# A change to a kernel

A Trainium2 kernel in raw Bass. Each change is traced through the code before it is run; then its result is given, and at the end why.

## The inputs

From the reference program:

~~~python
D_MODEL = 1024
BATCH = 1
SEQ = 512
DEPTH = 1
D_SSM = 512
SSM_GROUP = 16
N_SSM_GROUPS = D_SSM // SSM_GROUP
SSM_STATE = 64
D_ATTN = 512
HEAD_DIM = 64
N_HEADS = D_ATTN // HEAD_DIM
D_MIX = D_SSM + D_ATTN
D_IN = D_SSM + 3 * D_ATTN
MOBA_BLOCK = 256
MOBA_TOPK = 3
Q_CHUNK = 32
N_BUCKETS = 32
MAX_DISTANCE = 128
N_MEM = 256
X_HEADS = 4
X_HEAD_DIM = 128
D_X = X_HEADS * X_HEAD_DIM
D_FF = 2816
CONV_W = 3
EPS = 1e-6
NEG = -1e30
kernel_name = 'hybrid_s5_moba_memxattn_convffn'
~~~

The reference program's inputs, by name, type and shape:

~~~text
x: float32 [1, 512, 1024]
mem: float32 [1, 256, 1024]
norm_mix: float32 [1, 1024]
w_in: float32 [1, 1024, 2048]
attn_qn: float32 [1, 64]
attn_kn: float32 [1, 64]
ssm_lam_re: float32 [1, 32, 64]
ssm_lam_im: float32 [1, 32, 64]
ssm_log_step: float32 [1, 32]
ssm_b_re: float32 [1, 32, 64, 16]
ssm_b_im: float32 [1, 32, 64, 16]
ssm_c_re: float32 [1, 32, 16, 64]
ssm_c_im: float32 [1, 32, 16, 64]
ssm_d: float32 [1, 512]
ssm_w_glu: float32 [1, 512, 512]
ssm_b_glu: float32 [1, 512]
gnorm_ssm: float32 [1, 512]
gnorm_attn: float32 [1, 512]
w_out: float32 [1, 1024, 1024]
rel_bias: float32 [32, 8]
norm_xattn: float32 [1, 1024]
norm_mem: float32 [1, 1024]
x_wq: float32 [1, 1024, 512]
x_wkv: float32 [1, 1024, 1024]
x_wo: float32 [1, 512, 1024]
x_qn: float32 [1, 128]
x_kn: float32 [1, 128]
norm_ffn: float32 [1, 1024]
ffn_w_up: float32 [1, 1024, 5632]
ffn_conv_w: float32 [1, 3, 1, 5632]
ffn_conv_b: float32 [1, 5632]
ffn_w_down: float32 [1, 2816, 1024]
~~~

## The kernel

This version passes the check below. Parts that the changes do not touch are left out, as marked.

~~~python
import math
from contextlib import ExitStack
import numpy as np
import concourse.bass as bass
from concourse import mybir
T = 512
TT = T // 128
D = 1024
KD = D // 128
DS = 512
G, CG, NS = 32, 16, 64
GP = G // 2
H, HD = 8, 64
M = 256
MT = M // 128
# ... lines 16 to 19 left out
NEG = -1e30
NB, MAXD = 32, 128
L = 8
NC = T // L
QG = 8
NQ = G // QG
QP = QG // 2
# ... lines 27 to 36 left out
U_SSM, U_Q, U_K, U_V, U_MK, U_MV = 0, 4, 8, 12, 16, 20
# ... lines 38 to 61 left out
def bias_rows(rel_bias):
    own = np.arange(128)[:, None] + 128 - np.arange(256)[None, :]
    table = np.concatenate([rel_bias, np.full((1, H), NEG, np.float32)])
    rows = np.array([[bucket(d) if d >= 0 else NB for d in r] for r in own])
    return table[rows].transpose(0, 2, 1).reshape(128, H * 256)
def layer(nc, A, out):
    f32, f32r = mybir.dt.float32, mybir.dt.float32r
    ALU, ACT, AX = mybir.AluOpType, mybir.ActivationFunctionType, mybir.AxisListType
    scr_u = nc.dram_tensor("scr_u", (DS, L, NC), f32).ap()
# ... lines 71 to 73 left out
    with ctx:
        def sb(name, shape, dt=f32):
            return ctx.enter_context(nc.sbuf_tensor(name, shape, dt))
        def sem(name):
            return ctx.enter_context(nc.semaphore(name))
# ... lines 79 to 90 left out
        pw = sb("pw", [128, 2, GP, L + 1])
# ... lines 92 to 98 left out
        bc = sb("bc", [128, 3, GP, CG])
        ps = sb("ps", [128, GP, L + 1])
# ... lines 101 to 113 left out
        ca = region(R0, 2, 2, QP * (L + 1) * CG)
# ... lines 115 to 117 left out
        zb = region(R0 + 7424, 2, QP, NC)
        dtmp = region(R0 + 7936, 4, QP, NC)
        ptmp = region(R0 + 8960, 2, 576)
        yb = region(R0 + 10112, 512)
        bmat = region(R0 + 10112, 2, GP, CG)
        yst = region(R0 + 10624, 512)
        cmat = region(R0 + 11136, 3, GP, CG)
        bb = region(R0 + 11904, 2, GP, CG)
        ptb = region(R0, 4, 512)
        yrow = region(R0 + 2048, TT, 512)
        mkrow = region(R0 + 4096, MT, 512)
# ... lines 129 to 134 left out
        uT = region(R1, NQ, T)
        xv = region(R1, MT, 512)
# ... lines 137 to 142 left out
        xbc = qk[:, 2, :]
        x3row = region(R1 + 4096, 2, D)
        vrow = region(R1 + 4096, TT, 512)
        mrow = region(R1 + 4096, 2048)
        R2 = R1 + 6144
        w1p = [region(at, 2, 512) for at in (R0 + 2304, R2 + 2048, R2 + 3072, R0 + 2304)]
        turn_at = [region(at, GP, NC) for at in (R0 + 1152, R2)]
        qT = region(R2, 4, T)
        kT = region(R2 + 2048, 4, T)
        head_sq = {"q": pbuf, "k": kT}
        xr = region(R2, TT, D)
        cv = region(R2, 4, T)
        memT = mrow.rearrange("p (k t) -> p k t", k=KD)
        memr = region(R2 + 2048, MT, D)
# ... lines 157 to 162 stand in the diff
        par_in, gain_in = sem("par_in"), sem("gain_in")
        c_in, b_in = sem("c_in"), sem("b_in")
        bias_in, far_ok = sem("bias_in"), sem("far_ok")
        su0_out, su_out, u0_in, u_in = sem("su0_out"), sem("su_out"), sem("u0_in"), sem("u_in")
        t_in = [sem(f"t_in{q}") for q in range(NQ)]
        sy_out = [sem(f"sy_out{q}") for q in range(NQ)]
        y_in = [sem(f"y_in{q}") for q in range(NQ)]
        h_in, gffn_in = sem("h_in"), sem("gffn_in")
        out_done = sem("out_done")
        ident_ok, zero_ok, ones_ok = sem("ident_ok"), sem("zero_ok"), sem("ones_ok")
        half_ok, sums_ok = sem("half_ok"), sem("sums_ok")
        gq_ready = sem("gq_ready")
# ... lines 175 to 185 left out
        sq_done = sem("sq_done")
# ... lines 187 to 189 left out
        xr_ready, x2r_ready = sem("xr_ready"), sem("x2r_ready")
# ... lines 191 to 193 left out
        den_ready, turn_ready, ph_ready = sem("den_ready"), sem("turn_ready"), sem("ph_ready")
        w1p_ready, ca_ready = sem("w1p_ready"), sem("ca_ready")
# ... lines 196 to 212 left out
        def plan():
            use(4, "xb")
# ... lines 215 to 222 left out
            for q in range(NQ):
# ... lines 224 to 227 left out
                use(6, f"ye{q}"); use(7, f"yo{q}")
# ... lines 229 to 265 left out
        DONE = {U_SSM + 3: "u3"}
        DONE.update({U_Q + 3: "q3", U_K + 3: "k3", U_V + 3: "v3", U_MK + 3: "mk1", U_MV + 3: "mv1",
# ... lines 268 to 283 left out
        def read(eng, name, r=0):
            bank, n = uses[name]
            eng.wait_ge(bank_full[bank], r + (n + 1))
            return pb[bank]
        def drained(ins, name):
            ins.then_inc(bank_free[uses[name][0]], 1)
        def after_drain(eng, name, r=0):
            bank, n = uses[name]
            eng.wait_ge(bank_free[bank], r + (n + 1))
# ... lines 293 to 299 left out
        def pt_evac(eng, copy, s):
# ... lines 301 to 309 left out
            if s != SS_AT:
                drained(ins, f"pt{s}")
            return p
        def xp_evac(eng, copy, s):
# ... lines 314 to 319 left out
            drained(copy(ptb[:, s % 2, 0:M], read(eng, f"xp{s}")[:, 0:M]), f"xp{s}")
        def to_tokens(a):
            return a.rearrange("p (k i) -> p i k", i=L)
# ... lines 323 to 330 left out
        def chunk_src(c, r=0):
            u = 2 * c
            if u < U_MK:
                p, j = (u - U_Q) // 4, (u - U_Q) // 2 % 2
# ... lines 335 to 367 left out
        def load_chunk(eng, c, r=0):
# ... lines 369 to 372 left out
            eng.dma_start(raw[:, c % 2, :].rearrange("p (k n) -> p k n", k=src.shape[1]), src)\
# ... lines 374 to 380 left out
        def split_hi(act, u, r=0):
# ... lines 382 to 385 left out
            if g is None:
                ins = nc.scalar.activation(w_unit(u, 0), raw_unit(u), ACT.Copy)
            else:
                for k in range(2):
                    ins = nc.scalar.activation(w_unit(u, 0)[:, k, :], raw_unit(u)[:, k, :], ACT.Copy,
                                               scale=gcol[:, g + k:g + k + 1])
            ins.then_inc(hi_done, 1)
        def split_lo(dve, u, r=0):
            dve.wait_ge(hi_done, r * 4 + (u + 1))
            g = unit_gain(u)
            if g is None:
                ins = nc.vector.tensor_tensor(w_unit(u, 1), raw_unit(u), w_unit(u, 0).bitcast(f32), ALU.subtract)
            else:
                for k in range(2):
                    ins = nc.vector.scalar_tensor_tensor(
                        out=w_unit(u, 1)[:, k, :], in0=raw_unit(u)[:, k, :], scalar=gcol[:, g + k:g + k + 1],
                        in1=w_unit(u, 0)[:, k, :].bitcast(f32), op0=ALU.mult, op1=ALU.subtract)
            ins.then_inc(lo_done, 1)
        def mm3(ps, lh, ll, rh, rl_, first, last):
            nc.tensor.matmul(ps, lh, rh, start=first, stop=False)
            nc.tensor.matmul(ps, lh, rl_, start=False, stop=False)
            return nc.tensor.matmul(ps, ll, rh, start=False, stop=last)
# ... lines 408 to 450 left out
        EV = [("x", TT, D), ("mem", MT, D), ("q", TT * H, HD), ("k", TT * H, HD), ("mk", MT * XH, XD),
# ... lines 452 to 470 left out
        def row_square(act, event, t, row):
            if n_sq[0] > 0:
                act.wait_ge(sq_done, n_sq[0])
# ... lines 474 to 476 left out
            nc.scalar.activation(to[:, 0:row.shape[1]], row, ACT.Square, accum_out=sq[:, c:c + 1])\
                .then_inc(sq_done, 1)
        block = ctx.enter_context(nc.Block())
        @block.sync
        def _(sync):
# ... lines 482 to 490 left out
            sync.dma_start(first[:, :], A["first"]).then_inc(par_in, 16)
            for i in range(len(PIECES)):
                piece_load(i)
            sync.dma_start(bmat.rearrange("p i a c -> p (i a c)"), A["ssm_b"]).then_inc(b_in, 16)
            for t in range(TT):
                x_load(t)
            load_chunk(sync, 2)
            sync.dma_start(cmat[:, 0:2].rearrange("p i a c -> p (i a c)"), A["ssm_c"]).then_inc(c_in, 16)
            load_chunk(sync, 3)
            sync.dma_start(cols[:, :], A["cols"]).then_inc(gain_in, 16)
            sync.wait_ge(sq_done, TT)
# ... lines 502 to 508 stand in the diff
                v = scr_u.rearrange("(g c) i k -> i c g k", c=CG)
                for d in range(L):
                    sync.dma_start(ub[d * CG:(d + 1) * CG, groups, :], v[L - 1 - d][:, groups, :]).then_inc(done, 16)
            def t_load(q):
                after_drain(sync, f"ka{q}")
                after_drain(sync, f"kb{q}")
                if q == 0:
                    sync.wait_ge(zero_ok, 1)
                else:
                    read(sync, f"yo{q - 1}")
                for d in range(L):
                    sync.dma_start(toep[d * CG:(d + 1) * CG, :, (L - 1 - d) * CG:],
                                   kt[0:CG, :, 0:(d + 1) * CG]).then_inc(t_in[q], 16)
            def y_write(q):
                after_drain(sync, f"yo{q}")
                sync.dma_start(scr_y[q].rearrange("p g k -> p (g k)"), yb).then_inc(sy_out[q], 16)
            def y_back(q):
# ... lines 526 to 528 left out
                v = scr_y[q].rearrange("(j c) g k -> g c j k", c=CG)
                for g in range(QG):
                    sync.dma_start(yst[g * CG:(g + 1) * CG, :].rearrange("p (j k) -> p j k", j=L), v[g])\
# ... lines 532 to 560 left out
            for c in range(14, U_UP // 2):
                load_chunk(sync, c)
                if c == U_XQ // 2 + 1:
                    sync.wait_ge(logit_ready, TT * H)
                    sync.dma_start(gffn, A["norm_ffn"].to_broadcast([128, D])).then_inc(gffn_in, 16)
# ... lines 566 to 610 left out
        def _(pool):
            n_step = [0]
            def link(ins):
                n_step[0] += 1
                ins.then_inc(pool_step, 1)
                pool.wait_ge(pool_step, n_step[0])
            def mul(o, a, b):
                return nc.gpsimd.tensor_tensor(o, a, b, ALU.mult)
            def cmul(o_re, o_im, a_re, a_im, b_re, b_im, t1, t2):
                mul(t1, a_re, b_re)
                link(mul(t2, a_im, b_im))
                link(nc.gpsimd.tensor_tensor(o_re, t1, t2, ALU.subtract))
                mul(t1, a_re, b_im)
                link(mul(t2, a_im, b_re))
                return nc.gpsimd.tensor_tensor(o_im, t1, t2, ALU.add)
# ... lines 626 to 630 left out
            nc.gpsimd.memset(pw[:, 0, :, 0:1], 1.0)
            link(nc.gpsimd.memset(pw[:, 1, :, 0:1], 0.0))
            def view(t, *dims):
                n = int(np.prod(dims))
                names = "abcd"[:len(dims)]
                return t[:, 0:n].rearrange(f"p ({' '.join(names)}) -> p {' '.join(names)}",
                                           **{k: d for k, d in zip(names, dims)})
            def sub(o, a, b):
                return nc.gpsimd.tensor_tensor(o, a, b, ALU.subtract)
# ... lines 640 to 642 left out
            ab_re, ab_im, a_im = pw[:, 0, :, 1], pw[:, 1, :, 1], lam[:, GP:2 * GP]
            pool.wait_ge(lre_ready, 1)
            pool.wait_ge(stp_ready, 1)
            mul(c(3), c(11), c(2)).then_inc(sa_ready, 1)
            link(mul(c(4), a_im, c(2)))
            link(ts(c(13), c(4), 1 / (2 * math.pi), MAGIC, ALU.mult, ALU.add))
# ... lines 649 to 657 left out
            link(mul(c(9), c(10), c(10)))
            link(ts(c(9), c(9), -2.0, 1.0, ALU.mult, ALU.add))
            mul(ab_re, c(5), c(9))
            mul(ab_im, c(5), c(8)).then_inc(ab_ready, 1)
            pool.wait_ge(ab_ready, 1)
            link(sub(c(14), ab_re, ones[:, 0:1].to_broadcast([128, GP])))
            mul(c(15), c(14), c(11))
            mul(c(16), ab_im, a_im)
            mul(c(17), ab_im, c(11))
            link(mul(c(18), c(14), a_im))
            nc.gpsimd.tensor_tensor(c(15), c(15), c(16), ALU.add)
            link(sub(c(17), c(17), c(18)))
            pool.wait_ge(den_ready, 1)
            mul(c(0), c(15), c(12))
            link(mul(c(1), c(17), c(12)))
            pool.wait_ge(b_in, 16)
            t1, t2 = view(ptmp[:, 0, :], GP, CG), view(ptmp[:, 1, :], GP, CG)
            fb = [sp[:, i, :].unsqueeze(2).to_broadcast([128, GP, CG]) for i in (0, 1)]
            link(cmul(bb[:, 0], bb[:, 1], fb[0], fb[1], bmat[:, 0], bmat[:, 1], t1, t2))
            nc.gpsimd.memset(mhalf[:, :], -0.5).then_inc(half_ok, 1)
            nc.gpsimd.tensor_tensor(bc[:, 0], bb[:, 0], bb[:, 1], ALU.add).then_inc(sums_ok, 1)
            sub(bc[:, 1], bb[:, 1], bb[:, 0]).then_inc(sums_ok, 1)
            pool.wait_ge(half_ok, 1)
            def pow_event(i):
                name, w, _ = EV[i]
                pool.wait_ge(ms_ready, i + 1)
# ... lines 684 to 729 stand in the diff
                pool.wait_ge(gelu_ready, q + 1)
                link(nc.gpsimd.tensor_copy(xs[:, 0, 4 + q, :], yT[:, q, :]))
                nc.gpsimd.tensor_tensor(xs[:, 1, 4 + q, :], yT[:, q, :], xs[:, 0, 4 + q, :].bitcast(f32), ALU.subtract)\
                    .then_inc(glu_in, 1)
            def add(o, a, b):
                return nc.gpsimd.tensor_tensor(o, a, b, ALU.add)
            after_drain(pool, f"vi{NQ - 1}")
            nc.gpsimd.tensor_copy(bias[:, :, 0:256], far.unsqueeze(2).to_broadcast([128, H, 256])).then_inc(far_ok, 1)
            for q in range(3):
                glu_input(q)
            pow_event(EVN["mk"])
            pool.wait_ge(zz_ready, NQ)
            nc.gpsimd.tensor_scalar_mul(sg[:, 2, :], uT[:, 3, :], 0.5).then_inc(half_ready, 1)
            glu_input(3)
            def factor_rows(t):
                pool.wait_ge(rl_ready, t + 1)
                nc.gpsimd.tensor_copy(yrow[:, t, :].rearrange("p (h n) -> p h n", h=H),
                                      rl[:, H * t:H * t + H].unsqueeze(2).to_broadcast([128, H, HD]))                    .then_inc(rlrow_ready, 1)
            def y_sum(n):
                pool.wait_ge(ysq_ready, n + 1)
                return add(sg[:, 0, :], sg[:, 0, :], sg[:, n, :])
            def attention_sum(t):
                pool.wait_ge(yasq_ready, t + 1)
                add(yasum[:, t, :], yasq[:, 0, :], yasq[:, 1, :])
                link(add(yasq[:, 2, :], yasq[:, 2, :], yasq[:, 3, :]))
                add(yasum[:, t, :], yasum[:, t, :], yasq[:, 2, :]).then_inc(yasum_ready, 1)
            def output_low(i):
                u = U_XO + i
                pool.wait_ge(hi_done, u + 1)
                nc.gpsimd.tensor_tensor(w_unit(u, 1), raw_unit(u), w_unit(u, 0).bitcast(f32), ALU.subtract)\
# ... lines 760 to 778 left out
            def hidden_sums(i):
# ... lines 780 to 783 left out
                link(add(a21, a21, a22))
# ... lines 785 to 789 left out
        def _(act):
            n_step = [0]
            def link(ins):
                n_step[0] += 1
                ins.then_inc(act_step, 1)
                act.wait_ge(act_step, n_step[0])
            def A_(o, i, f, **k):
                return nc.scalar.activation(o, i, f, **k)
# ... lines 798 to 802 left out
            def piece_hi(i):
                k, n = PIECES[i]
                def w_hi():
                    act.wait_ge(piece_in[i], 32 if i else 16)
                    A_(piece_w(0, k, n), piece_raw(k, n), ACT.Copy).then_inc(k_hi if k + n - 1 in (0, 2) else hi_done, 1)
# ... lines 808 to 811 left out
                for d in range(k, k + n):
                    ins = A_(xs[:, 0, d, :], xt[:, d, :], ACT.Copy, scale=nmix[:, d:d + 1])
# ... lines 814 to 823 left out
            A_(sp[:, 6, :], sp[:, 3, :], ACT.Exp, scale=float(L)).then_inc(mag_ready, 1)
            for i in range(4):
                piece_hi(i)
            act.wait_ge(ang_ready, 1)
            A_(sp[:, 8, :], sp[:, 7, :], ACT.Sin)
            A_(sp[:, 10, :], sp[:, 7, :], ACT.Sin, scale=0.5).then_inc(sin_ready, 1)
            piece_hi(4)
            piece_hi(5)
            for t in range(TT):
                x_square(t)
            split_hi(act, U_Q)
# ... lines 835 to 840 stand in the diff
            for t in range(MT):
                row_square(act, "mem", t, memr[:, t, :])
            act.wait_ge(gain_in, 16)
            c = COL["attn_qn"]
            A_(gq[:, :], gcol[:, c:c + 1], ACT.Copy, scale=HD ** -0.5).then_inc(gq_ready, 1)
            def evac(name, dst, src=lambda p: p[:, :]):
                drained(A_(dst, src(read(act, name)), ACT.Copy), name)
            def weights_in(q):
                if q >= 2:
                    read(act, f"vi{q - 2}")
                evac(f"w1r{q}", w1[:, q % 2, 0, :])
                evac(f"w1i{q}", w1[:, q % 2, 1, :])
            def kernels_in(q):
                if q >= 1:
                    act.wait_ge(t_in[q - 1], 16 * L)
                for b, n in enumerate("ab"):
                    p = read(act, f"k{n}{q}")
                    for a in range(QP):
                        last = A_(kt[0:CG, 2 * a + b, :], p[32 * a:32 * a + CG, 0:128], ACT.Copy)
                    drained(last, f"k{n}{q}")
            def y_out(q):
                if q >= 1:
                    act.wait_ge(sy_out[q - 1], 16)
                for b, n in enumerate("eo"):
                    drained(A_(yb.rearrange("p (a b k) -> p a b k", b=2, k=NC)[:, :, b, :],
                               read(act, f"y{n}{q}")[:, 0:QP * NC].rearrange("p (a k) -> p a k", a=QP), ACT.Copy),
                            f"y{n}{q}")
            def rows(name, dst, tiles=range(TT)):
                for t in tiles:
                    c = EVC["x"] + t
                    p = read(act, f"{name}{t}")
                    ins = A_(dst[:, t, :], p[:, :], ACT.Copy, scale=rs[:, c:c + 1])
                    if name in head_sq:
                        ins = A_(head_sq[name][:, t, :], p[:, :], ACT.Square, scale=rs[:, c:c + 1])
                    drained(ins, f"{name}{t}")
            def m_hi(i):
                if i == 0:
                    act.wait_ge(memt_in, 16)
                for k in (2 * i, 2 * i + 1):
                    c = COL["norm_mem"] + k
                    A_(bs[:, 0, k * M:(k + 1) * M], memT[:, k, :], ACT.Copy, scale=gcol[:, c:c + 1]).then_inc(act_hi, 1)
            def qt_evac(t):
                p = read(act, f"qt{t}")[:, :].rearrange("p (a b) -> p a b", a=4)
                drained(A_(qT[:, :, t * 128:(t + 1) * 128], p, ACT.Copy, scale=gq[:, 0:1]), f"qt{t}")
            def kt_evac(t):
                c = COL["attn_kn"]
                drained(A_(kT[:, :, t * 128:(t + 1) * 128], read(act, f"kt{t}")[:, :].rearrange("p (a b) -> p a b", a=4),
                           ACT.Copy, scale=gcol[:, c:c + 1]), f"kt{t}")
            def gelu(q):
                act.wait_ge(zz_ready, q + 1)
                A_(to_tokens(yT[:, q, :]), uT[:, q, :].rearrange("p (i k) -> p i k", i=L), ACT.Gelu_apprx_tanh)\
                    .then_inc(gelu_ready, 1)
            split_hi(act, 7)
            load_chunk(act, 4)
            weights_in(0)
            split_hi(act, 8)
            act.wait_ge(turn_ready, 1)
            A_(ph[:, 1], turn_at[1], ACT.Sin, scale=-2 * math.pi)
            A_(ph[:, 0], turn_at[0], ACT.Sin, scale=-2 * math.pi, bias=quart[:, 0:1]).then_inc(ph_ready, 1)
# ... lines 900 to 906 stand in the diff
            split_hi(act, 11)
            load_chunk(act, 6)
            y_out(0)
            weights_in(1)
            kernels_in(1)
            split_hi(act, 12)
            load_chunk(act, 7)
            act.wait_ge(gq_ready, 1)
            qt_evac(0)
            split_hi(act, 13)
            for t in range(1, TT):
# ... lines 918 to 946 left out
            def mem_rows(name, dst, t):
                c = EVC["mem"] + t
                drained(A_(dst[:, t, :], read(act, f"{name}{t}")[:, :], ACT.Copy, scale=rs[:, c:c + 1]), f"{name}{t}")
            def tile_hi(name, dst):
                A_(dst, read(act, name)[:, :].rearrange("p (a n) -> p a n", a=4), ACT.Copy).then_inc(act_hi, 1)
# ... lines 952 to 957 left out
            def ya_hi(t):
                after_drain(act, f"pv{t}")
                A_(xs[:, 0, 4:8, t * 128:(t + 1) * 128], yrow[:, t, :].rearrange("p (a n) -> p a n", a=4), ACT.Copy)\
                    .then_inc(act_hi, 1)
            def factors_in(t):
                drained(A_(yrow[:, t, :], read(act, f"rl{t}")[:, :], ACT.Copy), f"rl{t}")
            def kx_in(i):
                drained(A_(kxT[:, 2 * i:2 * i + 2, :].rearrange("p h m -> p (h m)"), read(act, f"kx{i}")[:, :],
                           ACT.Copy, scale=gcol[:, COL["x_kn"]:COL["x_kn"] + 1]), f"kx{i}")
            def probabilities(s):
# ... lines 968 to 972 left out
                drained(A_(pbuf[:, s % 4, 0:n], p[:, 0:n], ACT.Exp, scale=-1.0, bias=nmx[:, s:s + 1],
# ... lines 974 to 979 left out
            for s in range(TT * H):
                if s % 2 == 1:
                    pt_evac(act, lambda o, i: A_(o, i, ACT.Copy), s - 1)
# ... lines 983 to 987 left out
                if s in GLU_AT:
# ... lines 989 to 991 left out
                    drained(A_(sg[:, m, :], read(act, f"z{m}")[:, :], ACT.Tanh, scale=0.5, bias=hbglu[:, m:m + 1]), f"z{m}")
                if s - 2 in GLU_AT:
# ... lines 994 to 996 left out
                    A_(xs[:, 0, c, :], yT[:, c, :], ACT.Copy, scale=gcol[:, g:g + 1]).then_inc(act_hi, 1)
# ... lines 998 to 1000 left out
                if s == 4:
                    act.wait_ge(zz_ready, NQ)
                    A_(sg[:, 3, :], uT[:, 3, :], ACT.Square).then_inc(cube_sq, 1)
# ... lines 1004 to 1037 left out
            def qx_rows(t):
                c = EVC["x2"] + t
                p = read(act, f"qx{t}")
                A_(qk[:, t, :], p[:, :], ACT.Copy, scale=rs[:, c:c + 1])
                if t >= 2:
                    act.wait_ge(ms_ready, EVN[f"qx{t - 2}"] + 1)
                drained(A_(sqr_x[:, t % 2, :], p[:, :], ACT.Square, scale=rs[:, c:c + 1]), f"qx{t}")
# ... lines 1045 to 1048 left out
            def x_probabilities(s):
# ... lines 1050 to 1056 left out
                link(A_(nmx[:, 48 + s:49 + s], nmx[:, 32 + s:33 + s], ACT.Copy, scale=rs[:, c:c + 1]))
                drained(A_(pbuf[:, s % 2, 0:M], p[:, 0:M], ACT.Exp, scale=rs[:, c:c + 1], bias=nmx[:, 48 + s:49 + s],
                           accum_out=lsum[:, 32 + s:33 + s]), f"xs{s}")
            x_probabilities(0)
            for s in range(TT * XH):
                if s % 2 == 1:
                    xp_evac(act, lambda o, i: A_(o, i, ACT.Copy), s - 1)
# ... lines 1064 to 1099 left out
            def down_hi(g):
                act.wait_ge(down_in[g % 3], landed(g))
                for n, (x, w, src) in enumerate(w_pieces(g)):
                    if g >= 2:
                        slot_used(act, g - 2, x + w - 1)
                    A_(w_block(g, 0)[:, x * 512:(x + w) * 512], src, ACT.Copy).then_inc(dw_hi, 1)
            def hidden_hi(g):
# ... lines 1107 to 1112 left out
                for x, w, src in h_pieces(g):
                    ins = A_(h_block(g, 0)[:, x * 256:(x + w) * 256], src, ACT.Copy)
# ... lines 1115 to 1125 left out
        def _(dve):
            n_step, n_hi = [0], [0]
            def link(ins):
                n_step[0] += 1
                ins.then_inc(dve_step, 1)
                dve.wait_ge(dve_step, n_step[0])
            V = nc.vector
            def tt(o, a, b, op):
                return V.tensor_tensor(o, a, b, op)
# ... lines 1135 to 1138 left out
            def lo_of(src, hi, lo, g=1.0):
                n_hi[0] += 1
                dve.wait_ge(act_hi, n_hi[0])
                return stt(lo, src, g, hi.bitcast(f32), ALU.mult, ALU.subtract)
            def mean_sq(name):
                n, eps = EV[EVN[name]][2], 4 * EPS if name == "ss" else EPS
                ts(ev(ms, name), ev(sq, name), 1.0 / n, eps, ALU.mult, ALU.add).then_inc(ms_ready, 1)
            def root(name, ready=None):
# ... lines 1147 to 1154 left out
                link(ts(t, t, -0.5, 1.5, ALU.mult, ALU.add))
# ... lines 1156 to 1175 left out
            def head_rows(name, src, tiles, heads, width):
                root(name)
                for t in tiles:
                    c = EVC[name] + (t - tiles[0]) * heads
                    v = src[:, t, :].rearrange("p (h n) -> p h n", h=heads)
                    tt(v, v, rs[:, c:c + heads].unsqueeze(2).to_broadcast([128, heads, width]), ALU.mult)\
# ... lines 1182 to 1185 left out
            one = ones[:, 0:1].to_broadcast([128, NC])
            V.tensor_tensor_scan(kidx[:, :], one, one, -1.0, ALU.mult, ALU.add)
            c = lambda i: sp[:, i, :]
            def piece_lo(i):
                k, n = PIECES[i]
                def w_lo():
# ... lines 1192 to 1195 left out
                    ins = tt(piece_w(1, k, n), piece_raw(k, n), piece_w(0, k, n).bitcast(f32), ALU.subtract)
# ... lines 1197 to 1203 left out
                for d in range(k, k + n):
                    ins = stt(xs[:, 1, d, :], xt[:, d, :], nmix[:, d:d + 1], xs[:, 0, d, :].bitcast(f32),
                              ALU.mult, ALU.subtract)
# ... lines 1207 to 1210 left out
            def turn_step():
                link(V.tensor_scalar_mul(c(19), c(7), L / (2 * math.pi)))
                link(V.tensor_scalar_add(c(20), c(19), MAGIC))
                link(stt(c(20), c(20), MAGIC, c(19), ALU.subtract, ALU.subtract))
                link(V.tensor_scalar_add(c(21), c(20), 96.0))
                link(V.tensor_scalar_sub(c(21), c(21), 96.0))
                link(tt(c(22), c(20), c(21), ALU.subtract))
            shape = [128, GP, NC]
            steps = kidx[:, :].unsqueeze(1).to_broadcast(shape)
            ta, tb, tc = turn_at[0], turn_at[1], ph[:, 0]
            def turns(step):
                if step == 0:
                    tt(ta, c(21).unsqueeze(2).to_broadcast(shape), steps, ALU.mult)
                    link(tt(tb, c(22).unsqueeze(2).to_broadcast(shape), steps, ALU.mult))
                if step == 1:
                    link(tt(tc, ta, tb, ALU.add))
                    link(V.tensor_scalar_add(tc, tc, MAGIC))
                if step == 2:
                    link(stt(tc, tc, MAGIC, ta, ALU.subtract, ALU.subtract))
                    link(tt(tb, tb, tc, ALU.subtract))
# ... lines 1231 to 1240 left out
            link(tt(c(12), c(12), c(23), ALU.add))
# ... lines 1242 to 1247 left out
            for m in (1, 2, 4):
                t = [turn_at[0][:, :, i * 4:i * 4 + m] for i in range(4)]
                b = [pw[:, i, :, m:m + 1].to_broadcast([128, GP, m]) for i in range(2)]
                a = [pw[:, i, :, 1:1 + m] for i in range(2)]
                tt(t[0], a[0], b[0], ALU.mult)
                tt(t[1], a[1], b[1], ALU.mult)
                tt(t[2], a[0], b[1], ALU.mult)
                link(tt(t[3], a[1], b[0], ALU.mult))
                tt(pw[:, 0, :, m + 1:2 * m + 1], t[0], t[1], ALU.subtract)
                last = tt(pw[:, 1, :, m + 1:2 * m + 1], t[2], t[3], ALU.add)
                if m < 4:
                    link(last)
                else:
                    last.then_inc(pw_ready, 1)
            dve.wait_ge(sq_done, TT)
            mean_sq("x")
            dve.wait_ge(pw_ready, 1)
# ... lines 1265 to 1283 stand in the diff
            mean_sq("mem")
            split_lo(dve, 8)
            def m_lo(i):
                if i == 0:
                    dve.wait_ge(memt_in, 16)
                for k in (2 * i, 2 * i + 1):
                    cc, at = COL["norm_mem"] + k, slice(k * M, (k + 1) * M)
                    lo_of(memT[:, k, :], bs[:, 0, at], bs[:, 1, at], gcol[:, cc:cc + 1])
            def scan(q):
                if q == 0:
                    dve.wait_ge(ph_ready, 1)
                else:
                    after_drain(dve, f"vi{q - 1}")
                    read(dve, f"yo{q - 1}")
                co, si = (ph[:, i, q * QP:(q + 1) * QP, :] for i in range(2))
                n = QP * NC
                def quad(bank, half):
                    return bank[:, half * n:(half + 1) * n].rearrange("p (g k) -> p g k", g=QP)
                br, bi = read(dve, f"vr{q}"), read(dve, f"vi{q}")
                r0, r1, i0, i1 = quad(br, 0), quad(br, 1), quad(bi, 0), quad(bi, 1)
                tt(r1, r0, co, ALU.mult)
                tt(dtmp[:, 0], i0, si, ALU.mult)
                tt(dtmp[:, 1], r0, si, ALU.mult)
                link(tt(i0, i0, co, ALU.mult))
                tt(r1, r1, dtmp[:, 0], ALU.add)
                link(tt(i0, i0, dtmp[:, 1], ALU.subtract))
                for g in range(QP):
                    decay = sp[:, 6, q * QP + g:q * QP + g + 1].to_broadcast([128, NC])
                    V.tensor_tensor_scan(i1[:, g, :], decay, r1[:, g, :], 0.0, ALU.mult, ALU.add)
                    last = V.tensor_tensor_scan(r0[:, g, :], decay, i0[:, g, :], 0.0, ALU.mult, ALU.add)
                link(last)
                tt(r1, i1, co, ALU.mult)
                tt(dtmp[:, 2], r0, si, ALU.mult)
                tt(dtmp[:, 3], r0, co, ALU.mult)
                link(tt(i1, i1, si, ALU.mult))
                drained(tt(zb[:, 0], r1, dtmp[:, 2], ALU.subtract), f"vr{q}")
                drained(tt(zb[:, 1], i1, dtmp[:, 3], ALU.add), f"vi{q}")
            def skip_in(q):
                dve.wait_ge(y_in[q], 16 * QG)
                g = gcol[:, COL["ssm_d"] + q:COL["ssm_d"] + q + 1]
                stt(uT[:, q, :], uT[:, q, :], g, yst, ALU.mult, ALU.add).then_inc(zz_ready, 1)
            def transposed(pre, dst, gain, scale, tiles=range(TT)):
                for t in tiles:
# ... lines 1327 to 1340 stand in the diff
            root("mem", mem_ready)
            split_lo(dve, 13)
            skip_in(0)
            head_event("k", qk, (0, 1), H, "k", False)
# ... lines 1345 to 1350 stand in the diff
            split_lo(dve, 16)
            head_rows("k", qk, range(TT), H, HD)
            skip_in(1)
            split_lo(dve, 17)
            split_lo(dve, 18)
            scan(3)
            split_lo(dve, 19)
            skip_in(2)
            split_lo(dve, 20)
            dve.wait_ge(bias_in, 16)
            dve.wait_ge(far_ok, 1)
            def normalise(bank, l0, heads, width, t):
                p = read(dve, bank)
                link(V.reciprocal(rl[:, 0:heads], lsum[:, l0:l0 + heads]))
                drained(tt(yrow[:, t, :].rearrange("p (h n) -> p h n", h=heads),
                           p[:, :].rearrange("p (h n) -> p h n", h=heads),
                           rl[:, 0:heads].unsqueeze(2).to_broadcast([128, heads, width]), ALU.mult), bank)
                after_drain(dve, bank)
            def tile_lo(name, hi, lo, last=True):
                ins = lo_of(read(dve, name)[:, :].rearrange("p (a n) -> p a n", a=4), hi, lo)
                drained(ins, name)
            def ya_scale(t):
                p = read(dve, f"pv{t}")
                after_drain(dve, f"rl{t}")
                drained(tt(yrow[:, t, :], p[:, :], yrow[:, t, :], ALU.mult), f"pv{t}")
# ... lines 1376 to 1382 left out
            def residual(name, t, half, factor=1.0):
                o = hres[:, t, half * 512:(half + 1) * 512]
                drained(stt(o, read(dve, name)[:, :], factor, o, ALU.mult, ALU.add), name)
            def g_residual(n):
                residual(f"g{n // 2}{n % 2}", n // 2, n % 2, rs[:, EVC["ss"] + n // 2:EVC["ss"] + n // 2 + 1])
            def logits(s):
                h, n = s % H, (s // H + 1) * 128
                p = read(dve, f"sc{s}")
                V.tensor_tensor_reduce(out=p[:, 0:n], in0=p[:, 0:n], in1=bias[:, h, 512 - n:512], scale=-1.0,
                                       scalar=3.0e38, op0=ALU.add, op1=ALU.min,
# ... lines 1393 to 1396 left out
            for s in range(TT * H):
# ... lines 1398 to 1404 left out
                if s == SS_AT:
                    drained(V.tensor_copy(ev(sq, "ss"), p[:, 384:384 + TT]), f"pt{SS_AT}")
# ... lines 1407 to 1414 left out
                if s == 5:
                    dve.wait_ge(cube_sq, 1)
                    stt(sg[:, 3, :], sg[:, 3, :], 1.0 / GELU_B, uT[:, 3, :], ALU.add, ALU.mult).then_inc(cube_ready, 1)
# ... lines 1418 to 1420 left out
                    by_step = lambda a: a.rearrange("p (i k) -> p i k", i=L)
                    stt(to_tokens(yT[:, 3, :]), by_step(sg[:, 3, :]), 1.0, by_step(sg[:, 2, :]), ALU.add, ALU.mult)\
                        .then_inc(gelu_ready, 1)
                if s in (MK_ROWS_AT, MK_ROWS_AT + 1):
                    t = s - MK_ROWS_AT
                    head_event("mk", mkrow, [t], XH, "mk", t == MT - 1)
                if s == MK_ROWS_AT + 6:
                    head_rows("mk", mkrow, range(MT), XH, XD)
# ... lines 1429 to 1434 left out
                if s - 1 in GLU_AT:
                    m = GLU_AT.index(s - 1)
                    after_drain(dve, f"z{m}")
                    stt(yT[:, m, :], sg[:, m, :], 1.0, yT[:, m, :], ALU.add, ALU.mult).then_inc(y2_ready, 1)
# ... lines 1439 to 1457 left out
            drained(V.tensor_copy(ev(sq, "ya"), p[:, 0:TT]), "sa")
# ... lines 1459 to 1479 left out
            dve.wait_ge(sq_done, TT + MT + TT)
# ... lines 1481 to 1495 left out
            def x3_mean(t):
                dve.wait_ge(sq_done, 2 * TT + MT + t + 1)
# ... lines 1498 to 1557 left out
            def weight_sums(i):
                b11, b12, b21, b22 = (stage[:, n, :] for n in range(4))
                dve.wait_ge(stage_in, 16 * (i + 1))
                link(tt(b11, b12, b11, ALU.subtract))
                tt(b12, b22, b12, ALU.subtract)
                link(tt(b22, b22, b11, ALU.subtract))
                tt(b21, b22, b21, ALU.subtract).then_inc(t_ready, 1)
            def up_round(i, last=False):
                for j in range(4):
# ... lines 1567 to 1572 left out
                    link(stt(o[:, 1:], p[:, 0:T - 1], tap[1], o[:, 1:], ALU.mult, ALU.add))
                    drained(stt(o[:, 2:], p[:, 0:T - 2], tap[0], o[:, 2:], ALU.mult, ALU.add), f"f{j}")
# ... lines 1575 to 1583 left out
            def down_lo(g):
                for n, (x, w, src) in enumerate(w_pieces(g)):
                    at = slice(x * 512, (x + w) * 512)
                    dve.wait_ge(dw_hi, pieces_before(g) + n + 1)
                    tt(w_block(g, 1)[:, at], src, w_block(g, 0)[:, at].bitcast(f32), ALU.subtract).then_inc(dw_lo, 1)
            def hidden_lo(g):
                dve.wait_ge(h_hi, g + 1)
                for x, w, src in h_pieces(g):
                    at = slice(x * 256, (x + w) * 256)
                    ins = tt(h_block(g, 1)[:, at], src, h_block(g, 0)[:, at].bitcast(f32), ALU.subtract)
                ins.then_inc(h_lo, 1)
            def to_output(name, i, j, t, op=ALU.add):
                o = hres[:, 2 * i + t, j * 512:(j + 1) * 512]
                return tt(o, o, read(dve, name)[:, :], op)
            def product_out(x, t):
# ... lines 1599 to 1603 left out
                drained(ins, f"e{x}{t}")
# ... lines 1605 to 1635 left out
            for t in range(2):
                to_output(f"d2{t}", 1, 0, t, ALU.subtract).then_inc(res_ready, 1)
        @block.tensor
        def _(pe):
            def mm(o, l, r, start=True, stop=True):
                return nc.tensor.matmul(o, l, r, start=start, stop=stop)
            def tr(o, i):
                return nc.tensor.transpose(o, i, ident[0:i.shape[0], 0:i.shape[0]])
# ... lines 1644 to 1664 left out
            def proj_tile(u, u0, pre, t):
                rows_tile(u, u0, 4, x_tile, t, TT, f"{pre}{t}")
            def proj(u, u0, pre):
                for t in range(TT):
                    proj_tile(u, u0, pre, t)
            def mk_tile(n):
                rows_tile(U_MK + n // MT, U_MK, 4, m_tile, n % MT, MT, f"mk{n % MT}")
            def mv_tile(n):
                rows_tile(U_MV + n // MT, U_MV, 4, m_tile, n % MT, MT, f"mv{n % MT}")
            pe.wait_ge(ident_ok, 1)
            def token_factors(name, event):
                p = fill(pe, name)
                for t in range(TT):
                    cc = EVC[event] + t
                    last = tr(p[:, t * 128:(t + 1) * 128], rs[:, cc:cc + 1].to_broadcast([128, 128]))
                filled(last, name)
# ... lines 1681 to 1687 left out
            for i, (k0, n) in enumerate(PIECES):
                if i == 0:
                    pe.wait_ge(u_hi, 1)
                    pe.wait_ge(k_hi, 1)
                    for m in range(4):
                        fill(pe, f"u{m}")
                        u_pass(m, 0, 0)
                pe.wait_ge(u_lo, i + 1)
                for k in range(k0, k0 + n):
                    for m in range(4):
                        for a in range(1 if k == 0 else 0, 3):
# ... lines 1699 to 1707 stand in the diff
            def weights_in(q):
                pe.wait_ge(w1p_ready, q + 1)
                for i, n in enumerate("ri"):
                    p = fill(pe, f"w1{n}{q}")
                    for g in range(QP):
                        last = tr(p[:, g * 128:(g + 1) * 128], w1p[q][:, i, g * 128:(g + 1) * 128])
                    filled(last, f"w1{n}{q}")
            def kernels_in(q):
                pe.wait_ge(ca_ready, q + 1)
                p = [fill(pe, f"k{n}{q}") for n in "ab"]
                for part in range(2):
                    for a in range(QP):
                        at = slice(a * (L + 1) * CG, a * (L + 1) * CG + L * CG)
                        for b in range(2):
                            rows = slice(b * NS, (b + 1) * NS)
                            last = mm(p[b][32 * a:32 * a + CG, 0:128], bb[rows, part, q * QP + a, :],
                                      ca[rows, q % 2, part, at], part == 0, part == 1)
                            if a == QP - 1 and part == 1:
                                filled(last, f"k{'ab'[b]}{q}")
            def states_in(q):
                pe.wait_ge(u_in if q else u0_in, 16 * L)
# ... lines 1729 to 1738 left out
            def outputs(q):
                pe.wait_ge(t_in[q], 16 * L)
# ... lines 1741 to 1743 left out
                for a in range(QP):
# ... lines 1745 to 1749 left out
                for a in range(QP):
                    at = (a * (L + 1) + 1) * CG
                    for part in range(2):
                        for c in range(2):
                            half = slice(c * 64, c * 64 + 64)
                            for b in range(2):
                                rows = slice(b * NS, (b + 1) * NS)
                                last = mm(p[b][half, a * NC + 1:(a + 1) * NC],
                                          ca[rows, q % 2, part, at + c * 64:at + c * 64 + 64],
                                          zb[rows, part, a, 0:NC - 1], False, a == QP - 1 and part == 1)
                                if a == QP - 1 and part == 1 and c == 1:
# ... lines 1761 to 1767 left out
            proj(5, U_Q, "q")
            weights_in(0)
            for t in range(TT):
                proj_tile(6, U_Q, "q", t)
# ... lines 1772 to 1775 left out
            proj(7, U_Q, "q")
            proj(8, U_K, "k")
# ... lines 1778 to 1780 left out
            for t in range(TT):
                proj_tile(9, U_K, "k", t)
                if t == 0:
                    states_in(1)
            for t in range(TT):
                head_transposes("qt", 0, qk, t)
                proj_tile(10, U_K, "k", t)
            outputs(1)
            proj(11, U_K, "k")
            weights_in(2)
            kernels_in(2)
            for t in range(TT):
                proj_tile(12, U_V, "v", t)
                if t == 0:
                    states_in(2)
            for t in range(TT):
                proj_tile(13, U_V, "v", t)
            for t in range(TT):
                proj_tile(14, U_V, "v", t)
# ... lines 1800 to 1802 left out
            for t in range(TT):
                proj_tile(15, U_V, "v", t)
# ... lines 1805 to 1850 left out
            def x_values(s):
# ... lines 1852 to 1854 left out
                for a in range(MT):
                    last = mm(p[:, h * XD:(h + 1) * XD], ptb[:, s % 2, a * 128:(a + 1) * 128],
                              xv[:, a, h * XD:(h + 1) * XD], a == 0, a == MT - 1)
# ... lines 1858 to 1861 left out
            NMK = 2 * TT + MT
# ... lines 1863 to 1893 left out
            def kx_transposes(i):
                pe.wait_ge(xn_ready, NMK)
                p = fill(pe, f"kx{i}")
                for h in range(2):
                    for t in range(MT):
# ... lines 1899 to 2007 left out
            for s in range(TT * XH):
# ... lines 2009 to 2020 left out
                prob_transposes("xp", "xs", s, MT, 2)
# ... lines 2022 to 2072 left out
            def down_phase(pre, g0, products):
                for g in range(g0, g0 + NP - 2):
                    for x in range(products):
                        for t in range(2):
                            p = fill(pe, f"{pre}{x}{t}") if g == g0 else pb[E_BANK[x][t]]
                            ins = down_product(g, x, t, p, g == g0, False)
                        ins.then_inc(down_used, 1)
                for x in range(products):
                    for t in range(2):
                        down_product(g0 + NP - 2, x, t, pb[E_BANK[x][t]], False, False)
                        filled(down_product(g0 + NP - 1, x, t, pb[E_BANK[x][t]], False, True), f"{pre}{x}{t}")
# ... lines 2084 to 2089 left out
def group_pairs(a, order):
    return a.reshape((GP, 2) + a.shape[1:]).transpose(order).reshape(128, -1)
# ... lines 2092 to 2108 left out
def kernel(**inputs):
# ... lines 2110 to 2114 left out
    for name, a in [(name, inputs[name]) for name in INPUTS] + list(laid_out(inputs).items()):
        a = np.ascontiguousarray(a)
        arrays[f"in_{name}"] = a
        aps[name] = nc.dram_tensor(f"in_{name}", a.shape, mybir.dt.from_np(a.dtype), kind="ExternalInput").ap()
# ... lines 2119 to 2122 left out
~~~

## The check

Each version is built for the chip and then run in the instruction-level simulator with its race detector on. The run must end, and the outputs must be finite and agree with the reference within bounds. A version can fail by a data race, a semaphore race, a deadlock, NaN or inf, wrong values, a read of memory that it has not written, or a refusal by the build. The simulator fills memory that was never written with NaN and refuses most reads of bytes that still belong to an earlier tile.

## Change 1, to the kernel above

~~~diff
--- before.py
+++ after.py
@@ -157,6 +157,7 @@
         pb = [ctx.enter_context(nc.psum_tensor(f"pb{i}", [128, 512], f32)) for i in range(8)]
         raw_in = [sem("raw_in0"), sem("raw_in1")]
         piece_in = [sem(f"piece_in{i}") for i in range(len(PIECES))]
+        u_ready = sem("u_ready")
         k_hi, u_hi, u_lo, x0_in = sem("k_hi"), sem("u_hi"), sem("u_lo"), sem("x0_in")
         x_in = [sem(f"x_in{t}") for t in range(TT)]
         mem_in, memt_in = sem("mem_in"), sem("memt_in")
@@ -502,7 +503,7 @@
             for t in range(MT):
                 sync.dma_start(memr[:, t, :], A["mem"][0, t * 128:(t + 1) * 128, :]).then_inc(mem_in, 16)
             def u_write(q):
-                after_drain(sync, f"u{q}")
+                sync.wait_ge(u_ready, q + 1)
                 sync.dma_start(scr_u[q * 128:(q + 1) * 128].rearrange("p i k -> p (i k)"), uT[:, q, :])\
                     .then_inc(su_out if q else su0_out, 16)
             def u_read(groups, done):
@@ -684,46 +685,11 @@
                 nc.gpsimd.tensor_tensor(ev(rs, name), ev(ms, name), mhalf[:, 0:w], ALU.pow).then_inc(pow_ready, 1)
             pow_event(EVN["x"])
             pool.wait_ge(pw_ready, 1)
-            def table(q, n, v, v_sum, v_dif, o, sign):
-                g0 = q * QP
-                shape = [128, QP, n, CG]
-                t1, t2 = view(ptmp[:, 0, :], QP, n, CG), view(ptmp[:, 1, :], QP, n, CG)
-                by_power = [a[:, g0:g0 + QP, 0:n].unsqueeze(3).to_broadcast(shape) for a in (ps, pw[:, 0], pw[:, 1])]
-                re, dif, both = (a[:, g0:g0 + QP, :].unsqueeze(2).to_broadcast(shape) for a in (v, v_dif, v_sum))
-                mul(t1, by_power[0], re)
-                mul(o[1], by_power[1], dif)
-                link(mul(t2, by_power[2], both))
-                nc.gpsimd.tensor_tensor(o[0], t1, t2, ALU.subtract)
-                return nc.gpsimd.tensor_tensor(o[1], o[1], t1, sign)
-            def w1p_table(q):
-                o = [view(w1p[q][:, i, :], QP, L, CG) for i in range(2)]
-                table(q, L, bb[:, 0], bc[:, 0], bc[:, 1], o, ALU.add).then_inc(w1p_ready, 1)
-                pool.wait_ge(w1p_ready, q + 1)
-            def ca_table(q):
-                if q >= 2:
-                    after_drain(pool, f"yo{q - 2}")
-                o = [view(ca[:, q % 2, i, :], QP, L + 1, CG) for i in range(2)]
-                table(q, L + 1, cmat[:, 0], bc[:, 2], cmat[:, 2], o, ALU.subtract).then_inc(ca_ready, 1)
-                pool.wait_ge(ca_ready, q + 1)
             nc.gpsimd.tensor_tensor(ps[:, :, :], pw[:, 0], pw[:, 1], ALU.add).then_inc(sums_ok, 1)
-            pool.wait_ge(sums_ok, 3)
-            w1p_table(0)
             pool.wait_ge(c_in, 16)
             nc.gpsimd.tensor_tensor(bc[:, 2], cmat[:, 0], cmat[:, 1], ALU.add)
             sub(cmat[:, 2], cmat[:, 0], cmat[:, 1]).then_inc(sums_ok, 1)
-            pool.wait_ge(sums_ok, 4)
-            ca_table(0)
             pow_event(EVN["mem"])
-            pool.wait_ge(sq_done, TT + MT)
-            w1p_table(1)
-            pool.wait_ge(ph_ready, 1)
-            ca_table(1)
-            w1p_table(2)
-            ca_table(2)
-            read(pool, "w1r0")
-            read(pool, "w1i0")
-            w1p_table(3)
-            ca_table(3)
             pow_event(EVN["k"])
             after_drain(pool, "v3")
             def glu_input(q):
@@ -835,6 +801,8 @@
             split_hi(act, U_Q + 1)
             by_step = lambda a: a.rearrange("p (k i) -> p i k", i=L)
             steps_first = lambda a: a.rearrange("p (i k) -> p i k", i=L)
+            for m in range(4):
+                drained(A_(steps_first(uT[:, m, :]), by_step(read(act, f"u{m}")[:, :]), ACT.Copy), f"u{m}")
             drained(A_(steps_first(xbc), by_step(read(act, "xb")[:, :]), ACT.Copy), "xb")
             split_hi(act, U_Q + 2)
             act.wait_ge(mem_in, 16 * MT)
@@ -900,7 +868,7 @@
             kernels_in(0)
             load_chunk(act, 5)
             split_hi(act, 9)
-            after_drain(act, "u3")
+            act.wait_ge(u_ready, 4)
             rows("q", qk)
             split_hi(act, 10)
             inv_root("q")
@@ -1265,19 +1233,48 @@
             turns(0)
             root("x", xr_ready)
             split_lo(dve, U_Q)
-            def u_evac(m):
-                by_step = lambda a: a.rearrange("p (k i) -> p i k", i=L)
-                steps_first = lambda a: a.rearrange("p (i k) -> p i k", i=L)
-                p = read(dve, f"u{m}")
+            def table(q, n, v, v_sum, v_dif, o, sign):
+                g0 = q * QP
+                shape = [128, QP, n, CG]
+                t1, t2 = (ptmp[:, i, 0:QP * n * CG].rearrange("p (a b c) -> p a b c", a=QP, b=n) for i in range(2))
+                o = [a.rearrange("p (a b c) -> p a b c", a=QP, b=n) for a in o]
+                by_power = [a[:, g0:g0 + QP, 0:n].unsqueeze(3).to_broadcast(shape) for a in (ps, pw[:, 0], pw[:, 1])]
+                re, dif, both = (a[:, g0:g0 + QP, :].unsqueeze(2).to_broadcast(shape) for a in (v, v_dif, v_sum))
+                tt(t1, by_power[0], re, ALU.mult)
+                tt(o[1], by_power[1], dif, ALU.mult)
+                link(tt(t2, by_power[2], both, ALU.mult))
+                tt(o[0], t1, t2, ALU.subtract)
+                return tt(o[1], o[1], t1, sign)
+            def w1p_table(q):
+                if q == 0:
+                    dve.wait_ge(sums_ok, 3)
+                if q == 3:
+                    read(dve, "w1r0")
+                    read(dve, "w1i0")
+                table(q, L, bb[:, 0], bc[:, 0], bc[:, 1], [w1p[q][:, i, :] for i in range(2)], ALU.add).then_inc(w1p_ready, 1)
+                dve.wait_ge(w1p_ready, q + 1)
+            def ca_table(q):
+                if q == 0:
+                    dve.wait_ge(sums_ok, 4)
+                if q >= 2:
+                    after_drain(dve, f"yo{q - 2}")
+                table(q, L + 1, cmat[:, 0], bc[:, 2], cmat[:, 2], [ca[:, q % 2, i, :] for i in range(2)], ALU.subtract)\
+                    .then_inc(ca_ready, 1)
+                dve.wait_ge(ca_ready, q + 1)
+            def u_scale(m):
+                after_drain(dve, f"u{m}")
                 if m == 0:
                     after_drain(dve, "xb")
-                drained(tt(steps_first(uT[:, m, :]), by_step(p[:, :]), steps_first(xbc), ALU.mult), f"u{m}")
-            for m in range(4):
-                u_evac(m)
+                tt(uT[:, m, :], uT[:, m, :], xbc, ALU.mult).then_inc(u_ready, 1)
+            u_scale(0)
             turns(1)
+            for m in range(1, 4):
+                u_scale(m)
+            w1p_table(0)
             split_lo(dve, U_Q + 1)
             split_lo(dve, U_Q + 2)
             turns(2)
+            ca_table(0)
             split_lo(dve, U_Q + 3)
             turns(3)
             dve.wait_ge(sq_done, TT + MT)
@@ -1327,14 +1324,18 @@
                     p = read(dve, f"{pre}{t}")
                     drained(ts(dst[:, :, t * 128:(t + 1) * 128], p[:, :].rearrange("p (a b) -> p a b", a=4),
                                gcol[:, COL[gain]:COL[gain] + 1], scale, ALU.mult, ALU.mult), f"{pre}{t}")
+            w1p_table(1)
             scan(0)
+            ca_table(1)
             split_lo(dve, 9)
             head_event("q", qk, range(TT), H, "q")
             split_lo(dve, 10)
             head_rows("q", qk, range(TT), H, HD)
+            scan(1)
             split_lo(dve, 11)
-            scan(1)
             split_lo(dve, 12)
+            w1p_table(2)
+            ca_table(2)
             dve.wait_ge(gain_in, 16)
             b = COL["ssm_b_glu"]
             V.tensor_scalar_mul(hbglu[:, :], gcol[:, b:b + 4], 0.5).then_inc(hb_ready, 1)
@@ -1345,6 +1346,8 @@
             split_lo(dve, 14)
             head_event("k", qk, (2, 3), H, "k")
             scan(2)
+            w1p_table(3)
+            ca_table(3)
             for i in range(4):
                 m_lo(i)
             split_lo(dve, 15)
@@ -1699,9 +1702,6 @@
                             last = u_pass(m, k, a)
                         if k == KD - 1:
                             filled(last, f"u{m}")
-                            if m == 1:
-                                pe.wait_ge(xr_ready, 1)
-                                token_factors("xb", "x")
                 if k0 + n in (2, 4, 6):
                     last.then_inc(unit_used, 1)
             proj(4, U_Q, "q")
~~~

### Trace

1. The hunks in order.
 - Semaphores: adds `u_ready`.
 - Sync: `u_write` waits `u_ready >= q + 1` in place of `after_drain(sync, f"u{q}")`.
 - Pool: `table`, `w1p_table`, `ca_table` and their waits (`sums_ok` 3 and 4, `sq_done`, `ph_ready`, `w1r0`, `w1i0`) go. The `ps`, `bc[:, 2]` and `cmat[:, 2]` producers stay.
 - Act: a loop drains banks `u0`..`u3` into `uT` before the `xb` drain.
 - Act: `after_drain(act, "u3")` before `rows("q", qk)` becomes `u_ready >= 4`.
 - Vector: `u_evac` becomes `u_scale` in SBUF, and the tables arrive (`w1p`, `ca`, `ptmp`).
 - Vector: tables 1 and 2 are placed, and `scan(1)` moves before `split_lo(dve, 11)`.
 - Vector: tables 3 follow `scan(2)`.
 - Tensor: three lines go from the projection loop: `if m == 1:`, `pe.wait_ge(xr_ready, 1)`, `token_factors("xb", "x")`.

2. `u_ready`. Only `u_scale` increments it, four times in vector order, by 1 each. `u_write(0)` waits 1 and `u_write(3)` waits 4. Every increment comes from one engine's in-order queue, so a value of q+1 means the first q+1 products are complete. The pattern of the name is sound, provided `u_scale` gets to run.

3. `u_scale`. It waits `after_drain(dve, f"u{m}")`, which is met by the act loop's `drained(A_(steps_first(uT[:, m, :]), ...))`, and for m = 0 also `after_drain(dve, "xb")`, met by act's `drained(A_(steps_first(xbc), ...), "xb")`. So both operands, `uT[:, m, :]` and `xbc`, are written before the multiply, and the waits are on the increments attached to the writing instructions. Both tensor inputs span 128 partitions and start at partition 0, which raises no quadrant issue. The operand order closes at `after_drain(dve, "xb")`, but that wait hangs on act getting past `read(act, "xb")`.

4. Who fills `xb` now? `read(act, "xb")` takes `bank, n = uses["xb"]` and does `eng.wait_ge(bank_full[bank], r + (n + 1))`. The plan starts with `use(4, "xb")`, which no hunk touches. It is the first printed line of `plan`, so n is 0 on bank 4 and act waits `bank_full[4] >= 1`. In the old program the tensor engine met it: after `filled(last, f"u{m}")` with m = 1 at the last k, it waited `xr_ready` and ran `token_factors("xb", "x")`, whose body does `p = fill(pe, name)`, four `tr` into `p`, then `filled(last, name)`.

5. Is the call placed elsewhere? The last hunk is the only one inside the tensor block. Its header, -1699,9 +1702,6, adds up to three removed lines and none added. No added line in any other hunk names `token_factors`. Lines 1681 to 1687 are left out, but they are unchanged; a fill of `xb` there would have made a second one beside the removed call, in a program that listed it once and passed. So in the new version nothing performs the fill of `xb`.

6. Could a later user of bank 4 meet the count instead? The body of `fill` is left out. What is printed is that `drained` increments `bank_free[4]` once per use and that the counts run per bank. If `fill` for use n waits for n frees, use 1 on bank 4 needs `bank_free[4] >= 1`, and that free is act's own `drained(..., "xb")`, which stands behind `bank_full[4] >= 1`. That is a closed circle. The purpose of `bank_free` speaks for the circle.

7. The hang by hand.
 - Tensor: fills `u0`..`u3`, finishes the loop, goes on to `proj(4, U_Q, "q")` and stops at the first fill of bank 4 or at a weight unit that does not arrive.
 - Act: drains `u0`..`u3`, then blocks at `read(act, "xb")`. `split_hi(act, U_Q + 2)`, the `mem` squares and all later evacuations stand behind it.
 - Vector: runs `root("x", xr_ready)` and `split_lo(dve, U_Q)`, then `u_scale(0)` blocks at `after_drain(dve, "xb")`.
 - Sync: `u_write(0)` waits `u_ready >= 1` for ever, so `scr_u` is not written and `u0_in` cannot come.
 - `xr_ready` is still incremented, but the printed wait on it that mattered is gone.

8. The moved tables. The inputs are `bb` and `bc[:, 0:2]` behind `sums_ok >= 3` and `cmat[:, 2]` behind `sums_ok >= 4`. The `bc[:, 2]` add carries no increment of its own, but the next pool instruction does; the Trainium skill's GPSIMD page says core k serves its own partitions of each instruction in turn, and completion needs all cores, so `sums_ok` 4 covers it. `pw` is covered by `dve.wait_ge(pw_ready, 1)`. `ptmp` reuse between tables is ordered by `link` and by the waits on `w1p_ready` and `ca_ready`.

9. Buffer reuse. `w1p[3]` shares R0 + 2304 with `w1p[0]`; the vector engine waits `read(dve, "w1r0")` and `read(dve, "w1i0")` first, which means the transposes have consumed slot 0. `ca[:, q % 2]` for q = 2 and 3 waits `after_drain(dve, f"yo{q - 2}")`. `w1p[1]` at R2 + 2048 lies over `memr`; `w1p_table(1)` comes after the vector engine's `dve.wait_ge(sq_done, TT + MT)`, which covers the act squares of `memr`. Any other reader of `memr` stands in left-out lines. These orders raise no printed fault.

10. `rows("q", qk)` overwrites `xbc = qk[:, 2, :]`. The wait `u_ready >= 4` holds it until all four multiplies have read `xbc`. That is right for the new reader, and is unreachable here in any case.

11. Weighing. The missing `xb` fill is met on every schedule, early, before any output is written. Act waits for `bank_full[4] >= 1`, the vector engine waits for act, and sync waits for the vector engine. The left-out body of `fill`, or a builder check that every planned use is filled, could change the form, but the printed lines show waits with no increment. The forecast is a deadlock.

Verdict before the run: it deadlocks (chance of passing: 3 in 100).

### Result

The version deadlocked.

~~~text
DeadlockException: Deadlock detected!
simulate(): machine quiescent with 46 timeline(s) still parked — deadlock:
  core 0 I-1913: parked on SemWait { wait: SyncWait { sync_type: semaphore, id: 168, ant_name: Some("bank_free4"), wait_mode: sem_ge_imm, wait_value: Some(1), wait_reg: None }, receive_overhead_ns: 7 }
  core 0 I-3597: parked on SemWait { wait: SyncWait { sync_type: semaphore, id: 154, ant_name: Some("lo_done"), wait_mode: sem_ge_imm, wait_value: Some(6), wait_reg: None }, receive_overhead_ns: 29 }
[cut]
~~~

## Trying a fix

Steps 4 and 5 found it. The parked wait `bank_free4` >= 1 lacks the free that act's `xb` drain supplies; `lo_done` >= 6 lacks `split_lo(dve, U_Q + 1)`, queued behind `u_scale(0)`. The other parked lines are cut. The tensor queue must fill `xb` after `xr_ready`, before `proj(4, U_Q, "q")`.

~~~diff
--- before.py
+++ after.py
@@ -1705,4 +1705,6 @@
                 if k0 + n in (2, 4, 6):
                     last.then_inc(unit_used, 1)
+            pe.wait_ge(xr_ready, 1)
+            token_factors("xb", "x")
             proj(4, U_Q, "q")
             def weights_in(q):
~~~

Act can drain `u0` to `u3` and then `xb`, so `u_scale` and the splits behind it proceed. `root("x", xr_ready)` stands before `u_scale(0)`, so the new wait closes no circle, and bank 4 gets its planned first use. The hang may have hidden a fault in the moved tables or in `scan(1)`; their printed waits cover the overlapping regions, but several bodies are left out. A pass is likely. Chance of passing: 82 in 100.

The patched version passed the check.

The run confirms that the missing fill was the fault and that no second one lay behind it in this check; the patched version was not run on a chip. The patch cures it. All of `proj(4, U_Q, "q")` waits for `xr_ready`, as it did before change 1, when that wait stood earlier in the same queue. The try's "before `proj(4, U_Q, "q")`" is too strong: the fill has to stand before the next fill of bank 4 and before any tensor wait that is met only behind `u_scale(0)`, such as one for `split_lo(dve, U_Q + 1)`. Its `lo_done` count rests on left-out early increments.

## Why change 1 failed

A planned use of a PSUM bank needs one fill for the read that waits on it. `use(4, "xb")` and `read(act, "xb")` both stayed, so the fill had to stay too. Before the change it stood inside the projection loop, behind `xr_ready` and ahead of every other use of bank 4.

A chip would be harmed too (not run): the code leaves a semaphore wait that nothing can satisfy, and the Trainium skill's page on debugging hangs lists unsatisfiable waits as a cause of hangs.

The trace in hindsight. The forecast was right, and steps 4 and 5 decided it.

Step 6 rested on the left-out body of `fill`; the parked wait on `bank_free4` does not settle that question, because the vector engine's `after_drain(dve, "xb")` waits for the same value. Step 7 leaves open where the tensor engine stops, and the message names no engine. Step 9 left open whether left-out lines read `memr`; the patched version keeps those tables and passed the check.

To carry over. When a change removes a producer call from one engine's block, search the whole diff for its new place and list each remaining wait on that bank or semaphore; a planned use that is read and drained but never filled stops the engines behind it.
